# A change to a kernel

A Trainium2 kernel in Tile. Each change is traced through the code before it is run; then its result is given, and at the end why.

## The inputs

From the reference program:

~~~python
D_MODEL = 1024
BATCH = 1
SEQ = 512
DEPTH = 2
CHUNK = 64
D_PLE = 256
N_EVEN = (DEPTH + 1) // 2
N_ODD = DEPTH // 2
D_FF = 2816
A_HEADS = 8
A_KV_HEADS = 2
A_GROUP = A_HEADS // A_KV_HEADS
A_HEAD_DIM = 64
A_WIDTH = A_HEADS * A_HEAD_DIM
A_KV_WIDTH = A_KV_HEADS * A_HEAD_DIM
A_WINDOW = 128
A_PREV_CHUNKS = A_WINDOW // CHUNK
B_WIDTH = 512
B_BLOCKS = 8
B_BLOCK = B_WIDTH // B_BLOCKS
B_CONV = 4
RG_C = 8.0
AB_PROJ = A_WIDTH + 2 * A_KV_WIDTH + 2 * B_WIDTH
C_HEADS = 8
C_HEAD_DIM = 128
C_WIDTH = C_HEADS * C_HEAD_DIM
C_CONV = 4
C_PROJ = 4 * C_WIDTH + 2 * C_HEADS
DN_ALPHA = (2.0 * DEPTH) ** 0.25
DN_BETA = (8.0 * DEPTH) ** -0.25
LN_EPS = 1e-5
NORM_EPS = 1e-6
NEG = -1e30
kernel_name = 'hybrid_swa_rglru_gdn_deepnorm_macaron'
~~~

The reference program's inputs, by name, type and shape:

~~~text
x: float32 [1, 512, 1024]
p: float32 [2, 1, 512, 256]
ffn1_wg: float32 [2, 1024, 2816]
ffn1_wu: float32 [2, 1024, 2816]
ffn1_wd: float32 [2, 2816, 1024]
ffn2_wg: float32 [2, 1024, 2816]
ffn2_wu: float32 [2, 1024, 2816]
ffn2_wd: float32 [2, 2816, 1024]
ln_g: float32 [2, 3, 1024]
ln_b: float32 [2, 3, 1024]
ple_wg: float32 [2, 1024, 1024]
ple_bg: float32 [2, 1024]
ple_wp: float32 [2, 256, 1024]
ab_w_in: float32 [1, 1024, 1792]
a_sinks: float32 [1, 8]
b_conv_w: float32 [1, 4, 512]
b_conv_b: float32 [1, 512]
b_wa: float32 [1, 8, 64, 64]
b_ba: float32 [1, 512]
b_wx: float32 [1, 8, 64, 64]
b_bx: float32 [1, 512]
b_lam: float32 [1, 512]
ab_w_out: float32 [1, 1024, 1024]
c_w_in: float32 [1, 1024, 4112]
c_conv_w: float32 [1, 4, 3072]
c_a_log: float32 [1, 8]
c_dt_bias: float32 [1, 8]
c_norm_g: float32 [1, 128]
c_w_out: float32 [1, 1024, 1024]
~~~

## The kernel

This version passes the check below. Parts that the changes do not touch are left out, as marked.

~~~python
import numpy as np
import concourse.bass as bass
import concourse.bacc as bacc
import concourse.tile as tile
from concourse import mybir
from concourse.bass_utils import run_bass_kernel_spmd
F32 = mybir.dt.float32
F32R = mybir.dt.float32r
AF = mybir.ActivationFunctionType
ALU = mybir.AluOpType
AX = mybir.AxisListType
P = 128
T = 512
D = 1024
DFF = 2816
KD = D // P
MF = DFF // P
NB = T // P
FULL = slice(0, T)
HALVES = (slice(0, T // 2), slice(T // 2, T))
NSLOT = 8
HSLOT = 4
FIRST = ((0, 2), (2, 4), (4, 8))
NRAW = 6
HT = T // 2
TA, TB = slice(0, HT), slice(HT, T)
FFN_ORDER = (("up", 0, 7), ("down", 0, 6), ("up", 7, 13), ("down", 6, 12), ("up", 13, MF),
             ("plain", 12, MF))
NPLAIN = 3
def stream_plan():
    def ffn():
        o = [("P", NPLAIN * 2 * KD)]
        for what, a, b in FFN_ORDER:
            if what == "up":
                o += [("S", KD // 2)] * (b - max(a, NPLAIN))
            elif what == "down":
                o += [("S", (b - a) // 2)] * (KD // 2)
            else:
                o += [("P", (b - a) * KD)]
        return o
    o = []
    for mixer in ((14 + 8) * KD + 8, (32 + 8) * KD):
        o += ffn() + [("P", mixer + 2 * NP1)] + ffn() + [("P", KD * KD + 2 * (KD - NP1))]
    return o
class Stream:
    def __init__(self):
        self.raw, self.steps, self.items = [], [], []
        run = 0
        for kind, n in stream_plan() + [("S", 0)]:
            if kind == "P":
                run += n
                continue
            while run:
                m = min(run, NSLOT)
                for c in range(0, m, HSLOT):
                    self.steps.append(("P", len(self.raw), c, min(HSLOT, m - c)))
                self.raw.append(m * P)
                run -= m
            if n:
                self.items.append((len(self.steps), len(self.raw), n))
                self.steps += [("S", len(self.items) - 1, r) for r in PRODUCTS]
                self.raw += [2 * n * P] * 2
        self.seq, begin = [], 0
        for v, s in enumerate(self.steps):
            if s[0] == "P":
                begin = v + 1
            self.seq.append((v if s[0] == "P" else max(v + EARLY.get(s[2], 0.0), min(v, begin - 4.5)), v))
        self.seq.sort()
        self.off = [0]
        for c in self.raw:
            self.off.append(self.off[-1] + c * P)
PRODUCTS = ("a11", "s3", "s2", "a22", "s1", "a12", "s4")
EARLY = {"s3": -9.2, "s2": -3.1, "a11": -2.5}
ALPHA = float((2.0 * 2) ** 0.25)
LN_EPS = 1e-5
NORM_EPS = 1e-6
VCOLS = {}
def _vec_layout():
    n = 0
    for name, w in (("ln_g", 48), ("ln_b", 48), ("ple_bg", 16), ("b_conv_w", 16), ("b_conv_b", 4),
                    ("b_ba", 4), ("b_bx", 4), ("b_lam", 4), ("c_conv_w", 96), ("c_norm_g", 1),
                    ("a_sinks", 8), ("c_a_log", 8), ("c_dt_bias", 8)):
        VCOLS[name] = (n, w)
        n += w
    return n
NV = _vec_layout()
CID, CONE, CTRI, CMASK, CIC, CLEV = 0, 128, 256, 384, 512, 544
LEVELS = (1, 2, 4, 8, 16)
NCONST = CLEV + 32 * len(LEVELS)
NEG = -1e30
class Op:
    __slots__ = ("eng", "name", "a", "kw", "out", "ins")
    def __init__(self, eng, name, a, kw):
        self.eng, self.name, self.a, self.kw = eng, name, a, kw
        aps = [x for x in a if isinstance(x, bass.AP)]
        self.out = aps[0]
        self.ins = aps[1:] + [x for n, x in kw.items() if n != "accum_out" and isinstance(x, bass.AP)]
def cells(ap):
    name = ap.tensor.name
    dims = list(ap.ap)
    c0 = ap.offset % dims[0][0]
    c1 = c0 + sum((n - 1) * st for st, n in dims[1:])
    return [(name, c) for c in range(c0 // P, c1 // P + 1)]
class Eng:
    SETS = {AF.Silu: 1, AF.Exp: 2, AF.Gelu_apprx_tanh: 4, AF.Abs_reciprocal_sqrt: 8, AF.Sqrt: 16, AF.Tanh: 7, AF.Abs: 2}
    LAT = 0.13
    def __init__(self, e, kind, k):
        self.e, self.kind, self.k, self.t, self.set = e, kind, k, 0.0, 0
        self.l = Later(self)
    def __getattr__(self, name):
        return lambda *a, **kw: self.issue(Op(self, name, a, kw))
    def issue(self, op):
        getattr(self.e, op.name)(*op.a, **op.kw)
        ready = self.k.ready
        t = max(self.t, self.at(op))
        if self.kind == "PE":
            for c in cells(op.out):
                t = max(t, self.k.avail.get(c[0], 0.0))
        self.t = t + self.cost(op)
        for c in cells(op.out):
            ready[c] = self.t + self.LAT
        if "accum_out" in op.kw:
            for c in cells(op.kw["accum_out"]):
                ready[c] = self.t + self.LAT + 0.1
    def at(self, op):
        ready = self.k.ready
        return max([ready.get(c, 0.0) for x in op.ins for c in cells(x)] + [0.0])
    def cost(self, op):
        ins, out, kw = op.ins, op.out, op.kw
        n = w = 1
        for d in (ins[0] if ins else out).shape[1:]:
            n *= d
        for d in out.shape[1:]:
            w *= d
        psum = any(x.space == bass.MemoryType.PSUM for x in ins)
        if self.kind == "PE":
            if op.name == "transpose":
                return max(0.027, 0.000417 * w)
            if ins[0].dtype == F32R:
                return max(0.107, 0.000417 * w) + 0.0133
            return 2 * max(0.107 * n / P, 0.000417 * w) + 0.004
        small = sum(1 for x in ins[1:] if x.shape[-1] == 1 and n > 1 and len(x.shape) == 2)
        if self.kind == "V":
            if op.name in ("tensor_scalar", "tensor_copy", "memset") and not psum:
                return 0.065 + 0.00053 * n + 0.062 * small
            if op.name == "reciprocal":
                return 0.07 + 0.0063 * n
            return 0.07 + 0.00104 * n + 0.062 * small
        if self.kind == "S":
            c = (0.053 if psum else 0.095) + 0.00083 * n + (0.093 if "accum_out" in kw else 0)
            c += 0.093 * sum(isinstance(kw.get(x), bass.AP) for x in ("scale", "bias"))
            if op.name == "activation":
                m = self.SETS.get(op.a[2])
                if m is not None and not (m & self.set):
                    self.set = m if m != 7 else 2
                    c += 1.29
            return c
        if ALU.pow in op.a:
            return 0.3 + 0.165 * n
        return 0.08 + (0.0008 if op.name == "memset" else 0.0028) * n
class Later:
    def __init__(self, eng):
        self.eng = eng
    def __getattr__(self, name):
        return lambda *a, **kw: Op(self.eng, name, a, kw)
class Kern:
    def __init__(self, tc, a, order):
        self.tc, self.nc, self.a, self.order = tc, tc.nc, a, order
        self.ready, self.avail = {}, {}
        self.V, self.S = Eng(tc.nc.vector, "V", self), Eng(tc.nc.scalar, "S", self)
        self.G, self.PE = Eng(tc.nc.gpsimd, "G", self), Eng(tc.nc.tensor, "PE", self)
        self.cnt = 0
        self.nslot = self.slot = self.pos = 0
        self.dt = 0.0
        self.st = Stream()
        self.units, self.raw, self.uses = {}, {}, {}
        self.ndma = self.nsplit = self.live = 0
        self.ahead = 6
        self.gens = []
        self.ticking, self.share = False, 0.0
        self.banks = [0.0] * 8
    def name(self, s):
        self.cnt += 1
        return f"{s}{self.cnt}"
    def tl(self):
        return self.big.tile([P, T], F32, tag="T", name=self.name("t"))
    def quarters(self):
        t = self.tl()
        return [t[:, c * P:(c + 1) * P] for c in range(4)]
    def tiny(self, n=8):
        if n <= 8:
            return self.tpool.tile([P, 8], F32, tag="y", name=self.name("y"))[:, 0:n]
        return self.t32pool.tile([P, 32], F32, tag="y32", name=self.name("y"))[:, 0:n]
    def st32(self):
        return self.spool.tile([P, 32], F32, name=self.name("s"))
    def ps(self):
        self.until(lambda: self.banks)
        return self.take_bank()
    def take_bank(self):
        t = self.banks.pop(0)
        p_ = self.psp.tile([P, T], F32, tag="ps", name=self.name("ps"))
        self.avail[p_.tensor.name] = t
        return p_
    def bank(self, keep=2):
        while len(self.banks) <= keep:
            yield None
        return self.take_bank()
    def psfree(self, eng):
        self.banks.append(eng.t + 0.1)
    def col(self, name, i, n=1):
        c = VCOLS[name][0] + i
        return self.vec[:, c:c + n]
    def due_at(self, op, lag=0.4):
        ops = op if isinstance(op, list) else [op]
        eng = ops[0].eng
        t = max(eng.at(o) for o in ops)
        if eng is self.PE:
            return t + PELAG
        if t <= eng.t + 0.2:
            t = 0.0
        return max(t - 0.1, eng.t - lag)
    def tick(self, share=None):
        if self.ticking:
            return False
        if share is not None:
            self.share = min(self.share + share, MAXSHARE)
        self.ticking = True
        moved = False
        for g in list(self.gens):
            n = 0
            while n < 12:
                n += 1
                op = g[1]
                if op is not None:
                    ops = op if isinstance(op, list) else [op]
                    if self.due_at(op) > self.PE.t or share is not None and ops[0].eng is self.PE and self.share <= 0.0:
                        break
                    t = self.PE.t
                    for o in ops:
                        o.eng.issue(o)
                    self.share -= self.PE.t - t
                    moved = True
                try:
                    g[1] = next(g[0])
                except StopIteration:
                    self.gens.remove(g)
                    moved = True
                    break
                if g[1] is None:
                    break
        self.ticking = False
        return moved
    def spawn(self, gen, prio=3):
        return self.enlist([gen, None, prio])
    def enlist(self, g):
        n = sum(1 for o in self.gens if o[2] <= g[2])
        self.gens.insert(n, g)
        return g
    def until(self, cond):
        n = 0
        while not cond():
            if not self.tick():
                at = [self.due_at(g[1]) for g in self.gens if g[1] is not None]
                self.PE.t = max(self.PE.t + 0.02, min(at) if at else 0.0)
            n += 1
            assert n < 100000
    def settle(self, *aps):
        at = max([self.ready.get(c, 0.0) for x in aps for c in cells(x)] + [0.0])
        while at > self.PE.t + 0.05:
            if not self.tick():
                nxt = [self.due_at(g[1]) for g in self.gens if g[1] is not None]
                self.PE.t = max(self.PE.t + 0.02, min([at] + nxt))
    def fetch(self):
        while self.ndma < len(self.st.raw) and self.live < NRAW:
            t, src = self.rawtile()
            self.nc.sync.dma_start(t[:, 0:src.shape[1]], src)
            self.dt = max(self.dt, self.PE.t + 3.5) + 0.0085 * src.shape[1] / 4
            self.landing(t, self.dt + 1.0 - self.PE.t)
    def rawtile(self):
        v, c, o = self.ndma, self.st.raw[self.ndma], self.st.off[self.ndma]
        t = self.wraw.tile([P, NSLOT * P], F32, tag="wraw", name=self.name("wr"))
        self.raw[v] = t
        self.uses[v] = 0
        self.ndma += 1
        self.live += 1
        return t, self.a["w"][o:o + P * c].rearrange("(p c) -> p c", p=P)
    def used(self, v, last):
        self.uses[v] += 1
        if self.uses[v] == last:
            del self.raw[v]
            self.live -= 1
            self.fetch()
    def splitter(self):
        V, S = self.V.l, self.S.l
        sums = {}
        for key, v in self.st.seq:
            step = self.st.steps[v]
            while key > self.pos + self.ahead:
                yield None
            if step[0] == "P":
                _, u, c, m = step
                while u not in self.raw:
                    yield None
                r, n = self.raw[u][:, c * P:(c + m) * P], m * P
            else:
                _, it, which = step
                _, u, n = self.st.items[it]
                n *= P
                while which == "s3" and u + 1 not in self.raw or which == "a11" and u not in self.raw:
                    yield None
                rows = lambda u_, c: self.wsrc(u_)[:, c * n:(c + 1) * n]
                if which == "s3":
                    a11, a21 = self.raw[u][:, 0:n], self.raw[u + 1][:, 0:n]
                    r = sums[it] = self.tl()[:, 0:n]
                    yield V.tensor_tensor(r, a21, a11, ALU.add)
                    self.used(u, 3)
                    self.addload(a21, rows(u + 1, 1))
                elif which in ("s2", "s4"):
                    r = sums[it] if which == "s2" else sums.pop(it)
                else:
                    r = self.raw[u + (which in ("s1", "a22"))][:, n * (which[2:] == "2"):][:, 0:n]
            hi, lo = self.tl(), self.tl()
            for c0, c1 in FIRST if v == 0 else ((0, HSLOT),):
                if c1 <= HSLOT:
                    c = slice(c0 * P, min(c1 * P, n))
                    yield S.copy(hi[:, c].bitcast(F32R), r[:, c])
                    yield V.tensor_tensor(lo[:, c].bitcast(F32R), r[:, c], hi[:, c], ALU.subtract)
            self.units[v] = (hi, lo)
            self.nsplit = key + 1
            if step[0] == "P":
                self.used(u, -(-self.st.raw[u] // (HSLOT * P)))
            elif which in ("a11", "a12"):
                self.used(u, 3)
            elif which in ("s1", "a22"):
                self.used(u + 1, 2)
            elif which == "s3":
                self.addload(r, rows(u + 1, 1))
            elif which == "s2":
                self.addload(r, rows(u, 1))
    def addload(self, t, src):
        self.nc.gpsimd.dma_start(t, src, accum_op=ALU.add)
        for c in cells(t):
            self.ready[c] = max(self.S.t, self.V.t, self.PE.t) + LOADD
    def wsrc(self, v):
        c, o = self.st.raw[v], self.st.off[v]
        return self.a["w"][o:o + P * c].rearrange("(p c) -> p c", p=P)
    def late(self):
        prio = 0 if self.nsplit <= self.pos + 2 else 4
        if prio != self.split_gen[2] and self.split_gen in self.gens:
            self.gens.remove(self.split_gen)
            self.split_gen[2] = prio
            self.enlist(self.split_gen)
        self.until(lambda: self.pos in self.units)
        self.units.pop(self.pos - 1, None)
    def w(self, desc):
        kind, u, c, m = self.st.steps[self.pos]
        assert kind == "P"
        if self.slot == 0:
            self.late()
        self.order.append(("P", u, c + self.slot, desc))
        hi, lo = self.units[self.pos]
        s = slice(self.slot * P, (self.slot + 1) * P)
        self.slot += 1
        if self.slot == m:
            self.slot, self.pos = 0, self.pos + 1
        self.nslot += 1
        return hi[:, s].bitcast(F32R), lo[:, s].bitcast(F32R)
    def mm3(self, out, w, xh, xl, start, stop):
        wh, wl = w
        xh, xl = xh.bitcast(F32R), xl.bitcast(F32R)
        ops = ((wl, xh), (wh, xh), (wh, xl))
        if self.nslot <= HSLOT:
            ops = ((wh, xh), (wh, xl), (wl, xh))
        for n, op in enumerate(ops):
            self.settle(*op)
            self.PE.matmul(out, *op, start=start and n == 0, stop=stop and n == 2)
            self.tick(SHARE * out.shape[-1] / T)
    def block(self, descs, forms, pairs, done):
        kind, it, _ = self.st.steps[self.pos]
        assert kind == "S" and self.st.items[it][0] == self.pos and self.st.items[it][2] == len(pairs)
        self.order.append(("S", self.st.items[it][1], descs, pairs))
        s12, s4q = self.tl(), self.tl()
        snaps = {"s1": s12[:, TA], "s2": s12[:, TB], "s4": s4q[:, TA], "q1": s4q[:, TB]}
        have = {}
        S = self.S.l
        def snap(name, p_):
            yield S.copy(snaps[name], p_[:, TA])
            have[name] = True
            self.avail[p_.tensor.name] = self.S.t + 0.1
        def product(p_, which, start, stop):
            assert self.st.steps[self.pos][1:] == (it, which)
            self.late()
            wh, wl = self.units[self.pos]
            for n, kp in enumerate(pairs):
                c = slice(n * P, (n + 1) * P)
                self.until(lambda: forms(kp, which) is not None)
                xh, xl = forms(kp, which)
                for m, (w_, x_) in enumerate(((wl, xh), (wh, xh), (wh, xl))):
                    op = w_[:, c].bitcast(F32R), x_.bitcast(F32R)
                    self.settle(*op)
                    self.PE.matmul(p_[:, TA], *op, start=start and n == 0 and m == 0,
                                   stop=stop and n == len(pairs) - 1 and m == 2, skip_group_check=True)
                    self.tick(SHARE * HT / T)
            self.pos += 1
        wait = lambda name: self.until(lambda: name in have)
        R = self.ps()
        product(R, "a11", True, True)
        self.spawn(snap("s1", R), 0)
        Q = self.ps()
        product(Q, "s3", True, True)
        self.spawn(snap("q1", Q), 0)
        wait("s1")
        product(R, "s2", False, True)
        self.spawn(snap("s2", R), 0)
        wait("q1")
        product(Q, "a22", False, True)
        self.spawn(done("c21", Q, snaps["s2"], lambda: "s2" in have), 1)
        wait("s2")
        product(R, "s1", False, True)
        self.spawn(snap("s4", R), 0)
        self.spawn(done("c22", snaps["q1"], snaps["s4"], lambda: "s4" in have), 1)
        X = self.ps()
        product(X, "a12", True, True)
        self.spawn(done("c11", X, snaps["s1"], lambda: True), 1)
        wait("s4")
        product(R, "s4", False, True)
        self.spawn(done("c12", R, None, lambda: True), 1)
    def halves_split(self, src, hi, lo):
        yield self.S.l.copy(hi.bitcast(F32R), src)
        yield self.V.l.tensor_tensor(lo.bitcast(F32R), src, hi, ALU.subtract)
    def diffs(self, b0, b1, F, key, home=None, free=None):
        V = self.V.l
        t12, t34 = self.tl(), self.tl()
        h12, l12, p3 = (self.tl() for _ in range(3))
        if home is None:
            p4 = self.tl()
            home = (p4[:, TA], p4[:, TB])
        d1, d2, d3, d4 = t12[:, TA], t12[:, TB], t34[:, TA], t34[:, TB]
        yield V.tensor_tensor(d3, b1[:, TB], b0[:, TB], ALU.subtract)
        yield from self.halves_split(d3, p3[:, TA], p3[:, TB])
        F[key, "s3"] = (p3[:, TA], p3[:, TB])
        yield V.tensor_tensor(d1, b0[:, TA], b0[:, TB], ALU.subtract)
        yield V.scalar_tensor_tensor(d2, d1, -1.0, b1[:, TB], ALU.mult, ALU.subtract)
        yield from self.halves_split(t12, h12, l12)
        F[key, "s1"], F[key, "s2"] = (h12[:, TA], l12[:, TA]), (h12[:, TB], l12[:, TB])
        yield V.scalar_tensor_tensor(d4, d2, -1.0, b1[:, TA], ALU.mult, ALU.subtract)
        while free is not None and not free():
            yield None
        yield from self.halves_split(d4, *home)
        F[key, "a22"] = home
    def landing(self, t, after=3.0):
        at = self.PE.t + after
        for c in cells(t):
            self.ready[c] = at
    def split(self, src, eng=None):
        xh, xl = self.tl(), self.tl()
        yield self.V.l.tensor_copy(xh.bitcast(F32R), src) if eng is self.V else self.S.l.copy(xh.bitcast(F32R), src)
        yield self.V.l.tensor_tensor(xl.bitcast(F32R), src, xh, ALU.subtract)
        return xh, xl
    def transposes(self, out, src, n=NB):
        return [self.PE.l.transpose(out[:, c * P:(c + 1) * P], src[:, c * P:(c + 1) * P], self.ident) for c in range(n)]
    def group(self, descs, x, nk=KD, halves=False):
        ps = [self.ps() for _ in descs]
        ws = {}
        for cs in (HALVES if halves else (FULL,)):
            for k in range(nk):
                xh, xl = x(k, cs)
                for m, (p_, d) in enumerate(zip(ps, descs)):
                    if (k, m) not in ws:
                        ws[k, m] = self.w(d(k))
                    self.mm3(p_[:, cs], ws[k, m], xh[:, cs], xl[:, cs], k == 0, k == nk - 1)
                    if not halves:
                        del ws[k, m]
        return ps
    def mtile(self, desc, x, nk=KD):
        p_ = self.ps()
        for k in range(nk):
            xh, xl = x(k, FULL)
            self.mm3(p_, self.w(desc(k)), xh, xl, k == 0, k == nk - 1)
        return p_
    def x(self, k, cs):
        half = 0 if cs.stop == T // 2 else 1
        self.until(lambda: self.napply[half] > k)
        return self.xh[k], self.xl[k]
    def h(self, k, cs):
        self.until(lambda: self.hs[k] is not None)
        return self.hs[k]
    def y(self, k, cs):
        self.until(lambda: self.ys[k] is not None)
        return self.ys[k]
    def ffn(self, i, n, l):
        wg, wu, wd = f"ffn{n}_wg", f"ffn{n}_wu", f"ffn{n}_wd"
        S, V = self.S.l, self.V.l
        xdone, xs, xf = self.xdone, self.xs, self.xf
        XF = {}
        scaled = []
        hf, HF = {}, {}
        self.hs = [None] * MF
        j0 = FFN_ORDER[-1][1]
        def xforms(kp):
            k0, k1 = 2 * kp, 2 * kp + 1
            while not (xdone(k0) and xdone(k1)):
                yield None
            for which, k, cs in (("a11", k0, TA), ("a12", k1, TA), ("s4", k1, TB)):
                XF[kp, which] = tuple(t[:, cs] for t in xs(k))
            yield from self.diffs(xf[k0], xf[k1], XF, kp, tuple(t[:, TB] for t in xs(k0)),
                                  lambda: self.nplain == NPLAIN)
            for m in (k0, k1):
                self.spawn(scale(m), 6)
        def scale(m):
            yield V.tensor_scalar(xf[m], xf[m], ALPHA, None, ALU.mult)
            scaled.append(m)
        def hforms(kp):
            while 2 * kp not in hf or 2 * kp + 1 not in hf:
                yield None
            b0, b1 = hf.pop(2 * kp), hf.pop(2 * kp + 1)
            t, hi, lo = (self.tl() for _ in range(3))
            yield from self.halves_split(b0[:, TA], t[:, TA], t[:, TB])
            HF[kp, "a11"] = t[:, TA], t[:, TB]
            yield from self.diffs(b0, b1, HF, kp)
            yield from self.halves_split(b1, hi, lo)
            HF[kp, "a12"], HF[kp, "s4"] = (hi[:, TA], lo[:, TA]), (hi[:, TB], lo[:, TB])
        def evac(j, pg, pu):
            t = self.tl()
            yield S.activation(t, pg, AF.Silu)
            self.psfree(self.S)
            yield V.tensor_tensor(t, t, pu, ALU.mult)
            self.psfree(self.V)
            hf[j] = t
        def gate_up(j):
# ... lines 531 to 555 left out
            self.block((lambda k: (wg, i, k, j), lambda k: (wu, i, k, j)),
                       lambda kp, r: XF.get((kp, r)), range(KD // 2), done)
        def down(mp, pairs, end):
            ends = {}
            def done(name, p_, s, ready):
# ... lines 561 to 591 left out
        self.ahead = AHEADS
        for what, a, b in FFN_ORDER:
            if what == "up":
                for j in range(max(a, NPLAIN), b):
                    if j % 2 and j < j0:
                        self.spawn(hforms(j // 2), 1.2)
                    gate_up(j)
            elif what == "down":
                for mp in range(KD // 2):
                    down(mp, range(a // 2, b // 2), lambda m: None)
        self.ffn_ln(i, l, lambda m: (lambda k: (wd, i, j0 + k, m)), lambda k, cs: self.h(j0 + k, cs), MF - j0)
    def ffn_ln(self, i, l, desc, y, nk):
        S, V, G, PE = self.S.l, self.V.l, self.G.l, self.PE.l
# ... lines 605 to 659 left out
    def resid_ln(self, i, l, fac, desc, y, nk, ngroup, nhalf):
        S, V, G, PE = self.S, self.V, self.G, self.PE
# ... lines 662 to 698 left out
        for m, p_ in enumerate(ps):
            self.spawn(first(p_) if m == 0 else take(m, p_, FULL, True, V), 1)
        for m in range(max(ngroup, 1), KD - nhalf):
            self.ahead = AHEADO
            self.spawn(take(m, self.mtile(desc(m), y, nk), FULL, True, V), 1)
# ... lines 704 to 724 left out
    def tail(self, i, l, half, cs, st):
        S, V, PE = self.S.l, self.V.l, self.PE.l
# ... lines 727 to 752 left out
    def apply(self, i, l, half, cs, k, A, mA):
        S, V = self.S.l, self.V.l
# ... lines 755 to 770 left out
    def load_p(self, i):
        self.p = [None, None]
        for k in range(2):
            t = self.tl()
            self.nc.sync.dma_start(t, self.a["p"][i, k])
            self.landing(t, 6.0)
            self.p[k] = yield from self.split(t)
    def ple_p(self, i, ms):
        def px(k, cs):
            self.until(lambda: self.p[k] is not None)
            return self.p[k]
        def evac(m, p_):
            t = self.tl()
            yield self.S.l.copy(t, p_)
            self.psfree(self.S)
            self.pp[m] = t
        for m in ms:
            self.spawn(evac(m, self.mtile(lambda k: ("ple_wp", i, k, m), px, 2)), 1.5)
    def ple(self, i):
        S, V = self.S.l, self.V.l
# ... lines 791 to 826 left out
        def x(k, cs):
            self.until(lambda: new[k] is not None)
            return new[k]
        self.x = x
        self.xdone = self.xs = lambda k: new[k]
    def softplus(self, x, n):
        S, V = self.S.l, self.V.l
# ... lines 834 to 843 left out
        yield V.scalar_tensor_tensor(p_, p_, 1.0, s, ALU.add, ALU.mult)
        yield V.tensor_scalar(o, x, 0.0, None, ALU.max)
        yield V.scalar_tensor_tensor(o, p_, 2.0, o, ALU.mult, ALU.add)
        return o
    def mixer_ab(self):
        S, V = self.S.l, self.V.l
# ... lines 850 to 878 left out
        def go(m, p_):
            self.spawn(self.bx_evac(m[1], p_) if m[0] == "bx" else evac(m, p_), 3 if m[0] == "q" else 1)
# ... lines 881 to 890 left out
    def attn(self, j, q):
        S, V, PE = self.S.l, self.V.l, self.PE.l
# ... lines 893 to 901 left out
        for pair in range(2):
# ... lines 903 to 912 left out
            for hh in heads:
# ... lines 914 to 920 left out
                if pair == 0:
                    for bi, (b, k0, k1, c0) in enumerate(segs):
                        yield V.tensor_reduce(nm[:, 2 * hh + bi:2 * hh + bi + 1], sc[hh][:, c0:c0 + k1 - k0], AX.X, ALU.max)
                else:
                    yield V.tensor_reduce(of(nm, hh), two(sc[hh]), AX.X, ALU.max)
                yield V.tensor_scalar(of(nm, hh), of(nm, hh), sink[hh], -1.0, ALU.max, ALU.mult)
                for bi, (b, k0, k1, c0) in enumerate(segs):
                    b_ = 2 * hh + bi
# ... lines 929 to 952 left out
    def conv(self, p_, cols, bias=None):
        S, V = self.S.l, self.V.l
        o = self.tl()
        if bias is None:
            yield S.activation(o, p_, AF.Identity, scale=cols[3])
        else:
            yield S.activation(o, p_, AF.Identity, bias=bias, scale=cols[3])
        for d in (1, 2, 3):
            yield V.scalar_tensor_tensor(o[:, d:T], p_[:, 0:T - d], cols[3 - d], o[:, d:T], ALU.mult, ALU.add)
        self.psfree(self.V)
        return o
    def bx_evac(self, t, p_):
        o = yield from self.conv(p_, [self.col("b_conv_w", j * 4 + t) for j in range(4)], self.col("b_conv_b", t))
        hi, lo = yield from self.split(o)
        self.rg[t] = [o, hi, lo]
    def gates(self, t):
        self.until(lambda: self.rg[t] is not None)
        x, xh, xl = self.rg[t]
        one = lambda k, cs: (xh, xl)
        pa = self.mtile(lambda k: ("b_wa", 0, 0, t), one, 1)
        px = self.mtile(lambda k: ("b_wx", 0, 0, t), one, 1)
        self.spawn(self.rg_lru(t, x, pa, px))
    def rg_lru(self, t, x, pa, px):
        S, V = self.S.l, self.V.l
# ... lines 977 to 1001 left out
    def rg_sqrt(self):
        S = self.S.l
        while self.sqrt < 4:
            yield None
        yield [S.activation(self.rg[t], self.rg[t], AF.Sqrt) for t in range(4)]
        self.sqrt = 5
        while any(b is None for b in self.bg):
            yield None
        yield [S.activation(b, b, AF.Gelu_apprx_tanh) for b in self.bg]
        self.sqrt = 6
    def mixer_c(self):
        S, V = self.S.l, self.V.l
# ... lines 1014 to 1020 left out
        def evac(m, p_):
            kind, h = m
            if kind == "z":
                t = self.tl()
                yield S.activation(t, p_, AF.Silu)
                self.psfree(self.S)
                self.zs[h] = t
                return
            ti = {"q": 0, "k": 8, "v": 16}[kind] + h
            o = yield from self.conv(p_, [self.col("c_conv_w", j * 24 + ti) for j in range(4)])
            yield S.activation(o, o, AF.Silu)
            self.kqv[m] = o
# ... lines 1033 to 1045 left out
    def ba_proj(self):
        S, V, G, PE = self.S.l, self.V.l, self.G.l, self.PE.l
# ... lines 1048 to 1080 left out
        gd = self.dpool.tile([32, P], F32, name="gcd")
# ... lines 1082 to 1086 left out
    def gdn(self, h):
        S, V, G, PE = self.S.l, self.V.l, self.G.l, self.PE.l
# ... lines 1089 to 1096 left out
        k, q, v = (self.kqv.pop((x, h)) for x in "kqv")
        dt, egb = self.tl(), self.tl()
        self.nc.gpsimd.dma_start(b3(egb), self.gcd.rearrange("(c h) t -> h c t", c=NB)[h:h + 1].to_broadcast([P, NB, P]))
        self.landing(egb)
# ... lines 1101 to 1115 left out
        yield [PE.matmul(blk(pN, c), blk(k, c), blk(k, c), start=True, stop=True) for c in range(NB)]
        yield V.tensor_tensor(b3(dt), b3(egb), self.mask[:, None, :].to_broadcast([P, NB, P]), ALU.add)
        yield [S.activation(blk(dt, c), blk(dt, c), AF.Exp, bias=hc(self.ngc, c)) for c in range(NB)] + [
            S.activation(egb, egb, AF.Exp)]
        nk, br = self.tiny(4), self.tiny(4)
# ... lines 1121 to 1123 left out
        N = self.tl()
        for c in range(NB):
            yield V.scalar_tensor_tensor(blk(N, c), blk(pN, c), br[:, c:c + 1], blk(dt, c), ALU.mult, ALU.mult)
        self.psfree(self.V)
        pv = yield from self.bank()
# ... lines 1129 to 1134 left out
        at = self.tl()
        yield V.tensor_tensor(at, pA, dt, ALU.mult)
        self.psfree(self.V)
        self.Ns[h] = N
# ... lines 1139 to 1179 left out
        on = self.tl()
# ... lines 1181 to 1190 left out
    def inverse(self, hs):
        S, V, G, PE = self.S.l, self.V.l, self.G.l, self.PE.l
# ... lines 1193 to 1198 left out
        W = 32 * nc_
# ... lines 1200 to 1215 left out
        def lohi(t, s):
            v = t.rearrange("p (b g two s) -> p b g two s", two=2, s=s, g=16 // s)
            return v[:, :, :, 0, :], v[:, :, :, 1, :]
        minis = [(slice(32 * b, 32 * b + 32), slice(2 * pr, 2 * pr + 2), slice(32 * pr, 32 * pr + 32))
                 for pr in range(nc_ // 2) for b in range(4)]
        H = W // 2
# ... lines 1222 to 1241 left out
        Y = Y2
# ... lines 1243 to 1255 left out
        TA = self.tl()
# ... lines 1257 to 1270 left out
    def run(self):
        tc, nc, a = self.tc, self.nc, self.a
        V = self.V
        from contextlib import ExitStack
        with ExitStack() as es:
            pool = lambda **kw: es.enter_context(tc.tile_pool(**kw))
# ... lines 1277 to 1288 left out
            self.vec = self.const.tile([P, NV], F32, name="vec")
            cst = self.const.tile([P, NCONST], F32, name="cst")
            self.w16 = self.const.tile([P, KD * 16], F32, name="w16")
            at = 1.7
            def load(t, src):
                nonlocal at
                nc.sync.dma_start(t, src)
                at += 0.0057 * t.shape[1] / 4
                self.landing(t, at + 0.1)
            load(self.xf[0], a["x"][0])
# ... lines 1299 to 1308 left out
            load(self.w16, a["w16"])
            self.dt = at
            self.fetch()
            self.ident, self.ones = cst[:, CID:CID + P], cst[:, CONE:CONE + P]
            self.tri, self.mask = cst[:, CTRI:CTRI + P], cst[:, CMASK:CMASK + P]
            self.icomp, self.lev = cst[:, CIC:CIC + 32], cst[:, CLEV:NCONST]
            o2 = self.const.tile([P, 2 * P], F32R, name="o2")
            self.ones128, self.ones1024 = o2[:, 0:P], o2[:, P:2 * P]
            sm = self.const.tile([P, 16], F32, name="sm")
            self.epsln, self.one, self.mhalf = sm[:, 0:1], sm[:, 1:2], sm[:, 8:16]
            der = self.const.tile([P, 128], F32, name="der")
            self.lgp = der[:, 72:120]
            self.lgm, self.hbg, self.hba, self.hbx = der[:, 0:48], der[:, 48:64], der[:, 64:68], der[:, 68:72]
            G = self.G
# ... lines 1323 to 1329 left out
            def split_x():
                for k in range(KD):
                    self.xh[k], self.xl[k] = yield from self.split(self.xf[k], self.V if k == 0 else self.S)
                    self.napply = [k + 1, k + 1]
            self.sp2, self.sp4 = der[:, 120:124], der[:, 124:128]
            def constants():
                V = self.V.l
# ... lines 1337 to 1361 left out
NBIG = 87
NACT = 4
ZLAG = 4
NP1, NP2 = 5, 8
AHEADF, AHEADO = 10, 10
AHEADS, LOADD = 5, 7.0
PELAG, SHARE, MAXSHARE = 0.15, 0.25, 0.2
LOOK = 2
AB_ORDER = (("bx", 0), ("q", 2), ("bx", 1), ("q", 3), ("g", 0), ("bx", 2), ("g", 1), ("bx", 3), ("g", 2),
            ("bg", 0), ("g", 3), ("bg", 1), ("bg", 2), ("bg", 3))
def c_order():
    o = []
    for h in range(8 + ZLAG):
        o += [(x, h) for x in "kqv" if h < 8]
        o += [("z", h - ZLAG)] if h >= ZLAG else []
    return o
# ... lines 1378 to 1387 left out
        same = (r // (2 * s)) == (q // (2 * s))
# ... lines 1389 to 1394 left out
def alibi():
    slopes = (2.0 ** (-np.arange(1, 9, dtype=np.float32))).astype(np.float32)
    q = np.arange(P)[:, None]
    own, prev = np.arange(P)[None, :], np.arange(P)[None, :] - P
    key = np.concatenate([own, prev, own], 1)
    cq, ck = q // 64, key // 64
    ok = (ck <= cq) & (ck >= cq - 2)
    dist = np.abs(q - key).astype(np.float32)
    return np.where(ok[None], -slopes[:, None, None] * dist[None], np.float32(NEG)).astype(np.float32)
# ... lines 1404 to 1430 left out
def build():
    nc = bacc.Bacc("TRN2", target_bir_lowering=False, num_devices=1)
    shapes = {"w": (Stream().off[-1],), "x": (KD, P, T), "p": (2, 2, P, T), "vec": (P, NV), "cst": (P, NCONST),
              "w16": (P, KD * 16), "bias": (8, P, 384)}
    a = {n: nc.dram_tensor(n, s, F32, kind="ExternalInput").ap() for n, s in shapes.items()}
    a["out"] = nc.dram_tensor("out", (KD, P, T), F32, kind="ExternalOutput").ap()
    order = []
    with tile.TileContext(nc) as tc:
        with tc.manual_schedule():
            Kern(tc, a, order).run()
    return nc, order
def kernel(**inputs):
# ... lines 1443 to 1459 left out
    def put(name, cols):
        c, n = VCOLS[name]
        assert cols.shape == (P, n), (name, cols.shape)
        vec[:, c:c + n] = cols
    feat = lambda v: v.reshape(-1, P).T
# ... lines 1465 to 1482 left out
~~~

## The check

Each version is built for the chip and then run in the instruction-level simulator with its race detector on. The run must end, and the outputs must be finite and agree with the reference within bounds. A version can fail by a data race, a semaphore race, a deadlock, NaN or inf, wrong values, a read of memory that it has not written, or a refusal by the build. The simulator fills memory that was never written with NaN and refuses most reads of bytes that still belong to an earlier tile. Tile gives a tile its slot at its first write; tiles of one tag take their slots in the order in which the code first writes them, while other ready work may be reordered; a deadlock over slots is found when the kernel is built. The race detector takes semaphore waits and drains, with what follows from them, as order. Queue order serves between TensorE's matmuls and transposes, except in the row-tile case below; on another engine it does not order a compute instruction's write after an earlier compute instruction's read, whatever the distance. It also counts as data races, when nothing orders them, two engines on one PSUM bank and 32-partition quadrant, reads included; two matmuls from different row tiles of one tiling mode into one bank and quadrant; and two Pool instructions in which different Q7 cores both read or both write the same 16 partitions, the cores being counted from each operand's start partition. A wait on an engine's compute instruction covers its earlier compute instructions. Most reads of SBUF or PSUM bytes last written under another tensor's name are refused, padding included.

## Change 1, to the kernel above

~~~diff
--- before.py
+++ after.py
@@ -24,8 +24,8 @@
 NRAW = 6
 HT = T // 2
 TA, TB = slice(0, HT), slice(HT, T)
-FFN_ORDER = (("up", 0, 7), ("down", 0, 6), ("up", 7, 13), ("down", 6, 12), ("up", 13, MF),
-             ("plain", 12, MF))
+FFN_ORDER = (("up", 0, 7), ("down", 0, 6), ("up", 7, 15), ("down", 6, 14), ("up", 15, MF),
+             ("plain", 14, MF))
 NPLAIN = 3
 def stream_plan():
     def ffn():
~~~

### Trace

1. The diff has one hunk, `FFN_ORDER`.
   - The second "up" becomes 7..15 (was 7..13), and the second "down" becomes 6..14 (was 6..12).
   - The third "up" becomes 15..22, and "plain" becomes 14..22.
   - It touches the stream plan and weight packing order, the item widths, `j0`, and the number of tiles of tag "T" live in `ffn`. It adds no new PSUM tag.

2. Coverage of the hidden blocks.
   - "up" runs 0..6, 7..14, 15..21, which is all 22 blocks once, with 0..2 plain through `NPLAIN`.
   - "down" runs 0..5 and 6..13, and plain runs 14..21, also all 22 once.
   - `j0 = FFN_ORDER[-1][1]` is 14, and the final call uses `j0 + k` with `MF - j0` = 8.
   - `if j % 2 and j < j0` spawns `hforms` for pairs 1..6, pair 0 coming from the left-out lines, and the downs ask for `range(0, 3)` and `range(3, 7)`. Pair 6 needs j = 12 and 13, both inside 7..15. Indexing agrees.

3. Do the stream widths still fit?
   - The second down's items have n = (14-6)//2 = 4, formerly 3.
   - Raw tiles take `2 * n * P` = 1024 columns, and `wraw` is `NSLOT * P` = 1024.
   - In the splitter, `r = sums[it] = self.tl()[:, 0:n]` has n = 512 = T. The `FIRST`-else range `(0, HSLOT)` covers `min(512, 512)`, all four chunks.
   - The up items already have n = KD//2 = 4, so this width runs elsewhere.
   - `assert ... self.st.items[it][2] == len(pairs)` sees 4 and 4.
   - Plain rows become (22-14)*8 = 64 units against `nk` = 8 times eight outputs. They match.

4. Do weights reach the right place? `kernel` is partly left out, but `self.order.append(("S", ..., descs, pairs))` records pairs and descriptors, and `shapes["w"]` comes from `Stream().off[-1]`. Both derive from the same constant, so the packing follows. PSUM banks R, Q and X per block do not depend on n.

5. Does the "T" pool, `NBIG = 87`, still hold everything live? `tl()` has no wait on free slots, and `Kern` fixes the issue order under `manual_schedule`. A first write whose slot frees only by a later instruction of the same engine's order, or by work depending on it, cannot proceed.

6. Tiles of one hidden pair.
   - `hforms` takes `t, hi, lo`, and `diffs` takes `t12, t34`, `h12, l12, p3` and, with `home` None, `p4`.
   - After the splits `t12` and `t34` die. Seven stay: t, hi, lo, h12, l12, p3, p4.
   - All four output blocks `for mp in range(KD // 2)` read these seven, so none frees before the last mp of the down.
   - Second down before: 3 pairs, 21 tiles. After: 4 pairs, 28.

7. What else is live at that moment?
   - The third "up" still needs `XF`. That is the x splits `xs(k)`, 8 hi and 8 lo = 16, plus h12, l12, p3 for four pairs = 12.
   - The x tiles `xf` are eight more, if they lie in this pool. Pool lines are left out, but 87*2048 = 178176 bytes and six raw tiles of 4096 = 24576 make 202752. Of about 212992 usable (the Trainium skill's SBUF page gives ≈208 KiB), 10240 bytes remain before constants, so 16384 bytes of x cannot sit elsewhere.
   - Block `j0` adds a split pair, 2.
   - Sum: 16 + 12 + 8 + 28 + 2 = 66, formerly 59.

8. In the second ffn of a layer the plan puts `2 * NP1` ple_wp units in the mixer stretch, so five `self.pp` tiles wait for `ple`. That gives 71, formerly 66 to 68.

9. Weight lookahead with `self.ahead = AHEADS` = 5.
   - At the first product of an item, keys up to pos+5 are admitted.
   - Offsets 0 to 5 enter, plus a11 at +7 (shift -2.5) and s3 at +8 (shift -9.2). That is up to eight units of hi and lo, 16 tiles, and one or two `sums`.
   - The block adds `s12, s4q`, two more, and the previous block's may still be read by `done`.
   - Full lookahead therefore wants about 19 to 20 tiles. The new version has 87 - 71 = 16 left in the second ffn and 21 in the first, temporaries not counted. The splitter can lag, so 20 is a ceiling, yet 16 is only eight units with nothing for snaps and sums.

10. Can the shortage merely stall? The eventual free of HF tiles needs the later mp blocks. These need `self.units` written into new slots, in an issue order already fixed. The current product's matmuls would free weight tiles, but the splitter's copies on ScalarE stand ahead of the snap copies that TensorE's following products wait on. `manual_schedule` fixes ScalarE's order, so a blocked `S.copy` blocks the snaps too. A cycle follows once the count passes 87.

11. Does plain shrinkage help? `hs` falls from 20 tiles to 16 at the end of the third up, but that is a different moment from the second down's start.

12. Weighing: indices, widths and packing close. The surviving fault is seven more simultaneously live "T" tiles at a point already near 87. The exact total cannot be formed, because `down`, `gate_up` and the pool lines are left out. The forecast is a slot deadlock found at build; a pass would need a lagging splitter.

Verdict before the run: it deadlocks (chance of passing: 21 in 100).

### Result

The version deadlocked.

~~~text
DeadlockException: Deadlock detected!
Tile wr1861_9681 (needed by I-9682, InstDMACopy from kernel.py::276) is waiting for a slot of tag 'wraw' of pool 'wraw' (bufs=6); all of that tag's slots are held by wr1782_9236, wr1802_9295, wr1815_9402, wr1825_9438, wr1839_9544, wr1847_9570.
Tile t1853_9603 (needed by I-9612, InstTensorTensor from kernel.py::113) is waiting for a slot of tag 'T' of pool 'big' (bufs=87); all of that tag's slots are held by t1263_6536, t1264_6537, t1266_6539, t1267_6540, t1269_6542, t1270_6543, t1274_6567, t1275_6568, t1277_6571, t1280_6588, t1283_6603, t1284_6604, t1286_6610, t1290_6626, t1291_6627, t1293_6633, t1298_6650, t1305_6691, t1306_6692, t1316_6740, t1317_6741, t1339_6861, t1340_6862, t1341_6863, t1346_6896, t1347_6897, t1348_6898, t1359_6960, t1360_6961, t1361_6962, t1364_6996, t1365_6997, t1366_6998, t1619_8366, t1620_8367, t1621_8368, t [cut]
If the tiles on a line above must be live at the same time, raise bufs= for their tag or give some of them another tag.
  line 1444, in kernel: nc, order = build()
  line 1438, in build: with tile.TileContext(nc) as tc:
~~~

## Trying a fix

Steps 6 to 9 found this fault. The first write of t1853, a TensorTensor, waits on 'T' with all 87 slots held; t1619 to t1621 likely begin the hidden forms, but the list is cut. wr1861's six-slot wait follows. Splitting the four-pair down leaves fourteen form tiles per group.

~~~diff
--- before.py
+++ after.py
@@ -25,6 +25,6 @@
 HT = T // 2
 TA, TB = slice(0, HT), slice(HT, T)
-FFN_ORDER = (("up", 0, 7), ("down", 0, 6), ("up", 7, 15), ("down", 6, 14), ("up", 15, MF),
-             ("plain", 14, MF))
+FFN_ORDER = (("up", 0, 7), ("down", 0, 6), ("up", 7, 11), ("down", 6, 10), ("up", 11, 15),
+             ("down", 10, 14), ("up", 15, MF), ("plain", 14, MF))
 NPLAIN = 3
 def stream_plan():
~~~

Hidden blocks 0 to 13 still go through the block products and 14 to 21 through plain. The largest group again has three pairs, 21 form tiles, as in the passing kernel; the two new groups hold 14 each. Each pair keeps one later up block to finish its forms. New risks are items of width two, whose evacuations or load-adds may lag and hold slots, and an assumption in the left-out lines of down about two calls. Both weigh less than the tiles saved. Chance of passing: 83 in 100.

The patched version passed the check.

The run confirms that smaller groups let the order be built, with blocks 0 to 13 kept in block products; it was not run on a chip. The patch cures the fault for the check. It gives up the single four-pair down: two two-pair downs make eight blocks of width two, not four of width four. The guess that the left-out lines of `down` bear another call held. "wr1861's six-slot wait follows" is only likely: the message gives no order between the waits.

## Why change 1 failed

The deciding rule comes from the message: tiles that must be live together need that many slots of their tag. `tl()` waits for nothing and `manual_schedule` fixes the order, so a full tag closes a cycle when the instruction that frees a slot stands behind the waiter. What protected these lines before was that no down had more than three pairs.

On a chip. The build stops while the instructions are being ordered, so no program exists and nothing reaches a chip.

The trace in hindsight. The forecast was right. Steps 6 and 7 decided it: 21 to 28 hidden tiles, 59 to 66 live by the trace's count.

Step 8, "formerly 66 to 68": its own items give 59 + 5 = 64.

Step 9, "20 is a ceiling": at the second product the bound is 6, which also admits this item's `s4` (6), the next `s2` (+9 - 3.1 = 5.9) and the `s3` of the item after next (+15 - 9.2 = 5.8). With `a11` popped that is ten units, 20 tiles, and two sums and two snaps make 24.

Step 10, "A cycle follows once the count passes 87": the passing order's demand by the same count is 64 + 24 = 88, and it builds. A full tag closes a cycle only when the freeing instruction stands behind the waiter. Its blocked `S.copy` is a guess; the message names a TensorTensor.

Steps 7 and 8 lean on left-out `run`, `gate_up` and `ple` lines, and neither run confirms their mix. The first run settles that the shortage does not merely stall. The patched version shows that 14 blocks in the block products fit when no down has four pairs.

To carry over. When a change regroups a blocked loop under a fixed issue order, multiply the tiles kept per pair by the new group size, add what later phases still hold, and compare with `bufs`. Then check that the instruction freeing a slot does not stand behind the one waiting for it.
